# A change to a kernel

A Trainium2 kernel in raw Bass. Each change is traced through the code before it is run; then its result is given, and at the end why.

## The inputs

From the reference program:

~~~python
D_MODEL = 1024
BATCH = 1
SEQ = 1024
DEPTH = 1
MIX_WIDTH = D_MODEL
POOL_WINDOWS = (2, 4, 8, 16)
N_POOL_GROUPS = 4
POOL_WIDTH = D_MODEL // 4
POOL_GROUP = POOL_WIDTH // N_POOL_GROUPS
CONV_WIDTH = D_MODEL // 4
CONV_HEADS = 4
CONV_K = 3
HEAD_DIM = 64
N_Q_HEADS = (D_MODEL // 2) // HEAD_DIM
N_KV_HEADS = 2
GQA_GROUP = N_Q_HEADS // N_KV_HEADS
Q_WIDTH = N_Q_HEADS * HEAD_DIM
KV_WIDTH = N_KV_HEADS * HEAD_DIM
WINDOW = 128
BLOCK = 128
IN_SIZES = (POOL_WIDTH, CONV_WIDTH, CONV_WIDTH, CONV_WIDTH, Q_WIDTH, KV_WIDTH, KV_WIDTH)
IN_WIDTH = POOL_WIDTH + 3 * CONV_WIDTH + Q_WIDTH + 2 * KV_WIDTH
D_FF = 2816
EPS = 1e-6
NEG_INF = -1e30
kernel_name = "hybrid_pool_conv_swa_sink_block"
_drawn_inputs = setup_inputs
def setup_inputs(seed: int = 0) -> dict:
    key = jax.random.key(seed)
    ks = jax.random.split(key, 16)
    f32 = jnp.float32
    def nrm(k, shape, scale):
        return jax.random.normal(k, shape, f32) * scale
    def gain(k, width):
        return 1.0 + 0.1 * jax.random.normal(k, (DEPTH, width), f32)
    return {
        "x": nrm(ks[0], (BATCH, SEQ, D_MODEL), 1.0),
        "norm_mix_pre": gain(ks[1], D_MODEL),
        "w_in": nrm(ks[2], (DEPTH, D_MODEL, IN_WIDTH), D_MODEL ** -0.5),
        "pool_w": nrm(ks[3], (DEPTH, N_POOL_GROUPS, POOL_GROUP, POOL_GROUP), POOL_GROUP ** -0.5),
        "pool_scale": gain(ks[4], POOL_WIDTH),
        "conv_w": nrm(ks[5], (DEPTH, CONV_K, CONV_WIDTH), CONV_K ** -0.5),
        "attn_sinks": nrm(ks[6], (DEPTH, N_Q_HEADS), 0.5),
        "w_o": nrm(ks[7], (DEPTH, MIX_WIDTH, D_MODEL), MIX_WIDTH ** -0.5),
        "norm_mix_post": gain(ks[8], D_MODEL),
        "norm_ffn_pre": gain(ks[9], D_MODEL),
        "ffn_w_up": nrm(ks[10], (DEPTH, D_MODEL, 2 * D_FF), D_MODEL ** -0.5),
        "ffn_conv_w": nrm(ks[11], (DEPTH, CONV_K, 2 * D_FF), CONV_K ** -0.5),
        "ffn_conv_b": nrm(ks[12], (DEPTH, 2 * D_FF), 0.02),
        "ffn_w_down": nrm(ks[13], (DEPTH, D_FF, D_MODEL), D_FF ** -0.5),
        "norm_ffn_post": gain(ks[14], D_MODEL),
    }
def setup_inputs(seed=0):
    import zlib
    import numpy as np
    out = dict(_drawn_inputs(seed))
    spreads = {}
    factors = {'attn_sinks': 8.0, 'ffn_conv_b': 3.532}
    for name, (base, spread) in spreads.items():
        noise = np.random.default_rng([zlib.crc32(name.encode()), seed]).standard_normal(out[name].shape)
        drawn = base * np.exp(spread * noise) if base else spread * noise
        out[name] = __import__('jax').numpy.asarray(drawn.astype(out[name].dtype))
    for name, factor in factors.items():
        out[name] = (out[name] * factor).astype(out[name].dtype)
    return out
~~~

## The kernel

This version passes the check below. Parts that the changes do not touch are left out, as marked.

~~~python
from contextlib import ExitStack
import concourse.bass as bass
import numpy as np
from concourse import mybir
F32 = mybir.dt.float32
F32R = mybir.dt.float32r
U32 = mybir.dt.uint32
ALU = mybir.AluOpType
ACT = mybir.ActivationFunctionType
AX = mybir.AxisListType
P = 128
SEQ = 1024
DM = 1024
KD = DM // P
NT = SEQ // P
HALF = 512
IN_W = 1792
NIN = IN_W // P
DFF = 2816
NF = DFF // P
# ... lines 21 to 23 left out
QK_SCALE = HD ** -0.5
# ... lines 25 to 27 left out
RAW = 4
SPLIT = 2
W_O0 = NIN
UP0 = W_O0 + KD
DOWN0 = UP0 + 2 * NF
IN_ORDER = (12, 13, 8, 9, 10, 11, 0, 1, 4, 6, 2, 5, 7, 3)
UNIT = [(b, kv) for kv in range(2) for b in range(3)]
UNIT += [(b, kv) for b in range(3, NT) for kv in range(2)]
UNITS = len(UNIT)
# ... lines 37 to 43 stand in the diff
                 (3, 0, False), (4, 4, False))
STEPS = 7 * HK
# ... lines 46 to 51 left out
def build(nc, consts, x, norm_mix_pre, w_in, pool_w, pool_scale, conv_w, attn_sinks, w_o,
# ... lines 53 to 58 left out
    s_dram = {i: nc.dram_tensor(f"s{i}_dram", (HK * P, HALF), F32, kind="Internal").ap()
# ... lines 60 to 68 left out
    with ctx:
        def alloc(stack, name, shape, dt=F32):
            return stack.enter_context(nc.sbuf_tensor(name, shape, dt))
        def sem(name):
            return ctx.enter_context(nc.semaphore(name))
# ... lines 74 to 85 left out
        wraw = alloc(ctx, "wraw", [P, RAW, DM])
        whi = alloc(ctx, "whi", [P, SPLIT, DM], F32R)
        wlo = alloc(ctx, "wlo", [P, SPLIT, DM], F32R)
# ... lines 89 to 100 left out
        h2hi = alloc(h2, "h2hi", [P, NT, KD, P], F32R)
        h2lo = alloc(h2, "h2lo", [P, NT, KD, P], F32R)
# ... lines 103 to 151 left out
        r_hi = [alloc(x2_, f"r_hi{i}", [P, 4, 4, P], F32R) for i in range(4)]
        r_lo = [alloc(x2_, f"r_lo{i}", [P, 4, 4, P], F32R) for i in range(4)]
        w2hi = alloc(x2_, "w2hi", [P, 2, DM], F32R)
        w2lo = alloc(x2_, "w2lo", [P, 2, DM], F32R)
        w_sums = alloc(x2_, "w_sums", [P, 4, HALF])
        yg = alloc(x2_, "yg", [P, 2, SEQ])
        yv = alloc(x2_, "yv", [P, 2, SEQ])
# ... lines 159 to 161 left out
        r_full = [alloc(x2a, f"r_full{i}", [P, 4, HALF]) for i in range(4)]
        x2a.close()
        x3_ = ExitStack()
# ... lines 165 to 170 stand in the diff
        def banks(b, n=2):
            return ps[:, b:b + n, :].rearrange("p b c -> p (b c)")
# ... lines 173 to 180 left out
        def conv_tap(j, c):
            at = 4 * NF + 2 + 2 * j + c
            return par_a[:, at:at + 1]
        def ffn_tap(j, f):
            return par_b[:, bass.ds(f, 1)] if j == 2 else par_a[:, bass.ds(2 * NF * j + f, 1)]
        def ffn_bias(f):
            return par_b[:, bass.ds(2 * NF + f, 1)]
# ... lines 188 to 195 left out
        landed = [sem(f"w_landed{i}") for i in range(RAW)]
# ... lines 197 to 202 left out
        w_summed = sem("down_weight_blocks_added")
        down_landed = [sem(f"down_landed{i}") for i in range(RAW)]
# ... lines 205 to 207 left out
        w_split = sem("w_split")
# ... lines 209 to 218 left out
        ht_split = sem("ht_split")
# ... lines 220 to 248 left out
        wo_norm = sem("wo_normed")
        x2_ready = sem("x2_ready")
# ... lines 251 to 256 stand in the diff
        summed = sem("weight_sums_made")
        u_rounded = sem("weight_entries_rounded")
# ... lines 259 to 262 left out
        yg_started = sem("gate_started")
        yv_started = sem("value_started")
        silu_done = sem("silu_done")
        up_freed = sem("up_convolved")
        act_ready = sem("act_ready")
        sum_ready = sem("act_sum_ready")
# ... lines 269 to 284 left out
        def turn_banks(i):
            return (4 + 2 * (i % 2) if i < NT else 2 + 4 * (i % 2)), 2
# ... lines 287 to 293 left out
        def buffer_saved(engine, p):
            engine.wait_ge(act_saved[p % 2], saved(p))
            if p >= HK:
                engine.wait_ge(act_added[p % 2], added(p))
        def sum_saved_of(engine, p):
            if p < HK:
                engine.wait_ge(sum_saved, 48 * (p + 1))
            else:
# ... lines 302 to 324 stand in the diff
            return b, b + 1, b + 2, b + 3
        @block.sync
        def _(sp):
            def buffer_free(n):
                if not isinstance(n, int) or n >= RAW:
                    sp.wait_ge(w_split, n - RAW + 1)
            def load_in(n):
                c = IN_ORDER[n]
                buffer_free(n)
                sp.dma_start(wraw[:, n % RAW, :].rearrange("p (k c) -> p k c", k=KD),
                             w_in_v[:, :, c * P:(c + 1) * P]).then_inc(landed[n % RAW], 16)
            def load_wo(k):
                n = W_O0 + k
                buffer_free(n)
                sp.dma_start(wraw[:, n % RAW, :], w_o[0, k * P:(k + 1) * P, :])\
                  .then_inc(landed[n % RAW], 16)
            def load_up(n, slot, pair, val):
                buffer_free(n)
                sp.dma_start(wraw[:, slot, :].rearrange("p (k c) -> p k c", k=KD),
                             w_up_v[:, :, bass.ds(pair * P + val * DFF, P)])\
                  .then_inc(landed[slot], 16)
            def load_step(s):
                i, k = divmod(s, HK)
                if s < RAW:
                    sp.wait_ge(u_split, 4 * (SEVEN - 2 + s // 2) + 4)
                else:
                    sp.wait_ge(d_split, s - RAW + 1)
# ... lines 352 to 357 left out
                if s == 2 * HK:
# ... lines 359 to 362 left out
                    sp.wait_ge(w_summed, 16 * 4)
                near, far = slice(k * P, (k + 1) * P), slice((HK + k) * P, (HK + k + 1) * P)
                act_src, w_src = {
                    1: (act_dram[near, 0:HALF], w_down[near, 0:HALF]),
                    2: (act_dram[far, 0:HALF], w_down[far, 0:HALF]),
                    3: (act_dram[far, HALF:], s_dram[4][near, :]),
                    4: (r_dram[4][near, :], w_down[far, HALF:]),
                    5: (r_dram[5][near, :], s_dram[1][near, :]),
                    6: (r_dram[6][near, :], s_dram[2][near, :]),
                    7: (r_dram[7][near, :], s_dram[3][near, :])}[DOWN_PRODUCTS[i][0]]
                raw = step_raw(s)
                sp.dma_start(wraw[:, raw, 0:HALF], act_src).then_inc(down_landed[raw], 16)
                sp.dma_start(wraw[:, raw, HALF:], w_src).then_inc(down_landed[raw], 16)
# ... lines 376 to 388 stand in the diff
                if p < HK:
                    sp.dma_start(act_dram[rows, 0:HALF], yv[:, j, 0:HALF]).then_inc(act_saved[j], 16)
                    sp.dma_start(r_dram[7][rows, :], yv[:, j, HALF:]).then_inc(act_saved[j], 16)
                    sp.wait_ge(sum_ready, p + 1)
                    for i in (5, 6, 4):
                        sp.dma_start(r_dram[i][rows, :], act_sum).then_inc(sum_saved, 16)
                else:
                    sp.dma_start(act_dram[rows, :], yv[:, j, :]).then_inc(act_saved[j], 16)
# ... lines 397 to 413 left out
            sp.dma_start(par_rows[0:4 * NF, 0, :], taps[0:4 * NF, :]).then_inc(params_in, 16)
# ... lines 415 to 430 left out
            for k in range(KD):
                load_wo(k)
            sp.wait_ge(pv_done, UNITS)
            sp.wait_ge(mix_conv, 3)
            sp.wait_ge(pool_out, 2)
# ... lines 436 to 442 stand in the diff
                sp.dma_start(x2_dram[t * P:(t + 1) * P, :], x2b[:, t % 2, :])\
                  .then_inc(x2_saved[t % 2], 16)
                if t < NT - 1:
                    sp.dma_start(xres[:, :], x_d[(t + 1) * P:(t + 2) * P, :])\
                      .then_inc(xres_in, 16)
# ... lines 448 to 454 stand in the diff
            for s in range(RAW):
                load_step(s)
            save_act(NF - 3)
            save_act(NF - 2)
            for s in range(RAW, 2 * RAW):
                load_step(s)
            save_act(NF - 1)
            for s in range(2 * RAW, STEPS):
# ... lines 463 to 483 left out
        def _(pool):
# ... lines 485 to 487 left out
            def root(i, seen):
                pool.wait_ge(squared, seen)
                pool.tensor_scalar(meansq[:, i:i + 1], sumsq[:, i:i + 1], 1.0 / DM, EPS,
                                   ALU.mult, ALU.add).then_inc(ms_ready, 1)
# ... lines 492 to 501 left out
            pool.wait_ge(ht_split, NT)
            for buf in (pool_u, sum_a, sum_b):
                pool.memset(buf[:, 0:PAD], 0.0).then_inc(pads, 1)
            for i, (d, k) in ((1, (1, 0)), (3, (0, 0)), (2, (0, 0)), (4, (0, 1))):
                pool.dma_start(s_dram[i][:, :], w_down_blocks[d, k]).then_inc(w_copied, 16)
            pool.wait_ge(w_copied, 16 * 4)
            pool.dma_start(s_dram[1][:, :], w_down_blocks[1, 1], accum_op=ALU.add)\
                .then_inc(w_summed, 16)
            pool.dma_start(s_dram[3][:, :], w_down_blocks[1, 0], accum_op=ALU.add)\
                .then_inc(w_summed, 16)
            pool.wait_ge(w_summed, 32)
            pool.dma_start(s_dram[2][:, :], s_dram[1][:, :], accum_op=ALU.add,
                           max_dma_last_dim=4 * HALF).then_inc(w_summed, 16)
            for i in range(NT, 3 * NT):
                root(i, i + 1)
            def whole_quarter(i, out):
                hi, lo = (block_of(h, i).rearrange("p t k c -> p t (k c)") for h in (h2hi, h2lo))
                pool.tensor_tensor(r_full[out][:, :, :], hi, lo, ALU.add).then_inc(quartered, 1)
            def sum_weights(q):
                pair = PLAIN + q
# ... lines 522 to 528 stand in the diff
                                   raw[:, 2:3, :].broadcast_to([P, 2, HALF]), ALU.add)\
                    .then_inc(summed, 1)
                pool.wait_ge(summed, 3 * q + 1)
                pool.tensor_tensor(w_sums[:, 2, :], w_sums[:, 1, :], raw[:, 0, :], ALU.add)\
                    .then_inc(summed, 1)
# ... lines 534 to 548 stand in the diff
                pool.wait_ge(act_ready, p + 1)
                pool.wait_ge(act_saved[k % 2], saved(k))
                pool.wait_ge(sum_saved, 48 * (k + 1))
                for i in (7, 6):
                    pool.dma_start(r_dram[i][rows, :], yv[:, j, HALF:], accum_op=ALU.add)\
                        .then_inc(act_added[j], 16)
                pool.wait_ge(sum_ready, p + 1)
# ... lines 556 to 561 stand in the diff
            add_act(NF - 1)
            for t in range(4):
                root(3 * NT + t, 3 * NT + 1 + t)
            for t in range(4):
                i = 3 * NT + 4 + t
                pool.wait_ge(squared, 3 * NT + 8 + t + 1)
                pool.tensor_tensor(sumsq[:, i:i + 1], half_sums[:, 2 * t:2 * t + 1],
                                   half_sums[:, 2 * t + 1:2 * t + 2], ALU.add)\
                    .then_inc(halves_added, 1)
                pool.wait_ge(halves_added, t + 1)
                pool.tensor_scalar(meansq[:, i:i + 1], sumsq[:, i:i + 1], 1.0 / DM, EPS,
                                   ALU.mult, ALU.add).then_inc(ms_ready, 1)
# ... lines 574 to 577 left out
        def _(act):
            def round_weight(base, q, hi, slot):
                n = base + RAW * q
                act.wait_ge(landed[base % RAW], 16 * (base // RAW + 1 + q))
                act.activation(hi[:, slot, :], wraw[:, base % RAW, :], ACT.Copy)\
                   .then_inc(w_rounded, 1)
            def round_ring(n):
                r = n if n < W_O0 else n - KD
                if r >= SPLIT:
                    act.wait_ge(proj_done, use_of[r - SPLIT] + 1 + (r - SPLIT == NIN - 1))
                round_weight(n, 0, whi, r % SPLIT)
            def square_x(t):
                act.wait_ge(xin_in[t % 3], 16 * (t // 3 + 1))
                if t >= 2:
                    act.wait_ge(turned, t - 1)
                act.activation(hrow_a[:, t % 2, :], xin[:, t % 3, :], ACT.Square,
# ... lines 594 to 599 stand in the diff
            square_x(1)
            round_ring(0)
# ... lines 602 to 604 left out
            round_ring(1)
# ... lines 606 to 622 left out
            act.activation(v_chan, take(1), ACT.Copy).then_inc(v_ready, 1)
# ... lines 624 to 639 left out
            def exps(u):
# ... lines 641 to 643 left out
                for i in range(4):
                    act.activation(prob[:, u % 2, i, :], s_sb[:, u % 2, i, :], ACT.Exp,
                                   bias=small[:, u % 2, 1, i:i + 1], scale=QK_SCALE,
# ... lines 647 to 673 left out
            def start_conv(c):
                act.wait_ge(conv_v, c + 1)
                act.activation(gate_y[:, :], conv_in[:, :], ACT.Copy,
                               scale=conv_tap(2, c)).then_inc(conv_y, 1)
# ... lines 678 to 697 left out
            def round_mix(t):
# ... lines 699 to 701 left out
                act.activation(mhi[t % 2][:, 4:8, :].rearrange("p (v k) c -> p v (k c)", v=2),
                               mix_att[:, t, :, 0:2, :].rearrange("p v k c -> p v (k c)"),
                               ACT.Copy).then_inc(mix_rounded, 1)
# ... lines 705 to 722 left out
            for t in range(NT):
# ... lines 724 to 727 left out
                act.activation(x2b[:, t % 2, :], banks(src), ACT.Square,
# ... lines 729 to 731 left out
                if t >= 1:
                    round_h(NT + t - 1, h2hi)
                act.wait_ge(x2_ready, t + 1)
# ... lines 735 to 769 stand in the diff
                before = 4 * q + i - RING
                if before >= 0:
                    act.wait_ge(seven_done, 7 * (before // 4) + ENTRY_LAST[before % 4])
                elif (4 * q + i) % RING >= 2:
# ... lines 774 to 780 stand in the diff
                    act.wait_ge(summed, 3 * q + (1 if i == 1 else 3))
                    src = w_sums[:, 0:2, :] if i == 1 else w_sums[:, 2:4, :]
                out = entry(q, i, False)
                act.activation(out[:, 0:1, :] if i == 3 else out, src, ACT.Copy)\
                   .then_inc(u_rounded, 1)
            def keep(q, which):
# ... lines 787 to 795 stand in the diff
                act.activation(out, ps[:, (v0, g1, v0)[which], :], ACT.Copy).then_inc(kept, 1)
            def start_gate(q):
                pair = PLAIN + q
                act.wait_ge(seven_done, 7 * q + 6)
                act.wait_ge(folded, 3 * q + 3)
                act.activation(yg[:, pair % 2, :], banks(4 * (pair % 2)), ACT.Identity,
                               bias=ffn_bias(pair), scale=ffn_tap(2, pair)).then_inc(yg_started, 1)
            def start_value(q):
                pair = PLAIN + q
                act.wait_ge(seven_done, 7 * q + 7)
                act.wait_ge(folded, 3 * q + 3)
                act.activation(yv[:, pair % 2, :], banks(4 * (pair % 2) + 2), ACT.Identity,
                               bias=neg_bias[:, pair:pair + 1], scale=ffn_tap(2, pair + NF))\
                   .then_inc(yv_started, 1)
            def round_step(s):
                i = s // HK
                before = s - DOWN_RING
                if s < 2:
                    act.wait_ge(seven_done, 7 * (SEVEN - 2) + 6 + s)
                elif s < 4:
                    act.wait_ge(seven_done, 7 * (SEVEN - 1) + 2 + s)
                elif s < DOWN_RING:
                    act.wait_ge(seven_done, 7 * SEVEN)
# ... lines 819 to 822 left out
                act.wait_ge(down_landed[step_raw(s)], 32 * (s // RAW + 1))
                hi, raw = step_place(s, False), wraw[:, step_raw(s), :]
                if i == NEGATED:
                    act.activation(hi[:, 0:HALF], raw[:, 0:HALF], ACT.Copy, scale=-1.0)
                    act.activation(hi[:, HALF:], raw[:, HALF:], ACT.Copy).then_inc(d_rounded, 1)
                else:
                    act.activation(hi, raw, ACT.Copy).then_inc(d_rounded, 1)
            def copy_product(i, t):
                out = {0: ffb[:, t, 0:HALF], 1: ffa[:, t, 0:HALF], 3: ffa[:, t, HALF:]}[i]
                act.wait_ge(bank_done, 4 * i + t + 1)
                act.activation(out, ps[:, t, :], ACT.Copy).then_inc(part_copied, 1)
            def square(src, total, seen):
                if seen > 0:
                    act.wait_ge(squared, 3 * NT + seen)
                act.activation(src[1], src[0], ACT.Square, accum_out=total).then_inc(squared, 1)
# ... lines 838 to 862 stand in the diff
                else:
                    for s in range(4):
                        round_step(s)
                start_gate(q)
            start_value(SEVEN - 1)
            start_silu(NF - 1)
# ... lines 869 to 884 left out
        def _(dve):
            steps = [0]
            def finish_step(instruction):
                instruction.then_inc(dve_step, 1)
                steps[0] = steps[0] + 1
                dve.wait_ge(dve_step, steps[0])
            def low_weight(base, q, hi, lo, slot):
                n = base + RAW * q
                dve.wait_ge(w_rounded, n + 1)
                dve.tensor_tensor(lo[:, slot, :], wraw[:, base % RAW, :], hi[:, slot, :],
                                  ALU.subtract).then_inc(w_split, 1)
            def low_ring(n):
                r = n if n < W_O0 else n - KD
                low_weight(n, 0, whi, wlo, r % SPLIT)
            def norm_x(t):
# ... lines 900 to 902 left out
                dve.scalar_tensor_tensor(hrow_a[:, t % 2, :], xin[:, t % 3, :], rstd[:, t:t + 1],
                                         gain_a[:, :], ALU.mult, ALU.mult)\
                   .then_inc(hrow_ready, 1)
            def low_h(i, hi, lo):
                dve.wait_ge(ht_rounded, i + 1)
                flat = "p k c -> p (k c)"
# ... lines 909 to 914 stand in the diff
            low_h(0, hhi, hlo)
            low_h(1, hhi, hlo)
            norm_x(2)
            low_ring(1)
# ... lines 919 to 941 left out
            dve.tensor_copy(par_a[:, :], ps[:, 6, 0:4 * NF + 8]).then_inc(par_ok, 1)
            dve.tensor_copy(par_b[:, :], ps[:, 7, 0:4 * NF]).then_inc(par_ok, 1)
# ... lines 944 to 1082 left out
            def low_mix(t):
                dve.wait_ge(mix_rounded, t + 1)
                dve.tensor_tensor(mlo[t % 2][:, 0:4, :], mix_pc[:, t, :, :],
                                  mhi[t % 2][:, 0:4, :], ALU.subtract)
                parts = [m[t % 2][:, 4:8, :].rearrange("p (v k) c -> p v (k c)", v=2)
                         for m in (mlo, mhi)]
                dve.tensor_tensor(parts[0], mix_att[:, t, :, 0:2, :]
                                  .rearrange("p v k c -> p v (k c)"), parts[1], ALU.subtract)\
                   .then_inc(mix_split, 1)
# ... lines 1092 to 1094 left out
            for c in range(2):
                dve.wait_ge(proj_done, NIN + 1 + c)
                gate_conv(1, banks(0), slice(4 * c, 4 * c + 4))
                if c == 0:
                    low_mix(0)
                    low_wo(0)
                    low_mix(1)
            for k in range(1, KD):
                low_wo(k)
            dve.wait_ge(gains_mix_in, 32)
            for t in range(NT):
                rows = x2b[:, t % 2, :]
                i = NT + 2 * t
# ... lines 1108 to 1125 stand in the diff
                                                   y[:, 1:], ALU.mult, ALU.add))
                dve.scalar_tensor_tensor(y[:, 2:], src[:, :SEQ - 2], ffn_tap(0, f), y[:, 2:],
                                         ALU.mult, ALU.add).then_inc(up_freed, 1)
            def low_step(s):
                dve.wait_ge(d_rounded, s + 1)
                hi, lo, raw = step_place(s, False), step_place(s, True), wraw[:, step_raw(s), :]
                if s // HK == NEGATED:
                    dve.scalar_tensor_tensor(lo[:, 0:HALF], raw[:, 0:HALF], -1.0, hi[:, 0:HALF],
# ... lines 1134 to 1136 left out
                else:
                    dve.tensor_tensor(lo, raw, hi, ALU.subtract).then_inc(d_split, 1)
            def gate_taps(p):
                dve.wait_ge(yg_started, p + 1)
                add_taps(yg[:, p % 2, :], banks(4 * (p % 2)), p)
            def value_taps(p):
                dve.wait_ge(yv_started, p + 1)
                add_taps(yv[:, p % 2, :], banks(4 * (p % 2) + 2), p + NF)
            def gate_value(p, sign):
                dve.wait_ge(up_freed, 2 * p + 2)
                dve.wait_ge(silu_done, p + 1)
                y, g = yv[:, p % 2, :], yg[:, p % 2, :]
                near, far = slice(0, HALF), slice(HALF, SEQ)
                if p < HK:
                    dve.scalar_tensor_tensor(y[:, near], y[:, near], sign, g[:, near],
                                             ALU.mult, ALU.mult)
                    dve.scalar_tensor_tensor(y[:, far], y[:, far], -sign, g[:, far],
                                             ALU.mult, ALU.mult).then_inc(act_ready, 1)
                else:
                    dve.scalar_tensor_tensor(y, y, sign, g, ALU.mult, ALU.mult)\
                       .then_inc(act_ready, 1)
                dve.wait_ge(act_ready, p + 1)
                if p >= 1:
# ... lines 1160 to 1179 stand in the diff
                hi, lo = entry(q, i, False), entry(q, i, True)
                raw = raw_blocks(PLAIN + q)
                if i == 0:
                    src = raw[:, 0:2, :]
# ... lines 1184 to 1190 stand in the diff
                pair = PLAIN + q
                g0, g1, v0, v1 = pair_banks(pair)
                dve.wait_ge(seven_done, 7 * q + 4 + which)
                dve.wait_ge(kept, 3 * q + 1 + which)
# ... lines 1195 to 1227 stand in the diff
                    low_entry(q + 1, 2)
                    fold(q, 1)
                    low_entry(q + 1, 3)
                else:
                    fold(q, 0)
# ... lines 1233 to 1241 left out
            def add_product(i, t):
                left, right = ffb[:, t, 0:HALF], ffb[:, t, HALF:]
                dve.wait_ge(bank_done, 4 * i + t + 1)
                if i == 2:
                    dve.wait_ge(part_copied, t + 1)
                    dve.tensor_tensor(right, ps[:, 4 + t, :], left, ALU.add).then_inc(part_added, 1)
                elif i == 4:
# ... lines 1249 to 1253 left out
                    dve.scalar_tensor_tensor(ps[:, 4 + t, :], right, -1.0, ffa[:, t, HALF:],
                                             ALU.mult, ALU.subtract).then_inc(part_added, 1)
                else:
                    dve.tensor_tensor(left, ps[:, t, :], left, ALU.add).then_inc(part_added, 1)
            def finish_tile(t):
# ... lines 1259 to 1263 left out
                dve.tensor_tensor(ob[:, t, :], ob[:, t, :], x2f[:, t, :], ALU.add).then_inc(final, 1)
# ... lines 1265 to 1289 left out
        def _(pe):
# ... lines 1291 to 1361 left out
            def score(u):
# ... lines 1363 to 1374 left out
                for e in range(2):
                    for g in range(2):
                        at = g * 2 * P + (first - b + 1) * P
# ... lines 1378 to 1418 left out
            for u in range(SLOTS):
# ... lines 1420 to 1424 left out
                if c == 0:
                    set_free(use_of[n])
                    pe.wait_ge(w_split, n + 1)
# ... lines 1428 to 1446 left out
            def first_two_tiles():
                for k in range(KD // 2):
                    pe.wait_ge(w_split, W_O0 + k + 1)
# ... lines 1450 to 1457 left out
                for t in range(2):
                    for k in range(KD // 2, KD):
                        if t == 0:
                            pe.wait_ge(w_split, W_O0 + k + 1)
                        last = out_channels(t, (k,))
                    last.then_inc(wo_done, 1)
            def out_project(t, ks):
                if ks[0] == 0:
                    pe.wait_ge(mix_split, t + 1)
                    pe.wait_ge(wo_norm, t - 1)
                last = out_channels(t, ks)
                if ks[-1] == KD - 1:
                    last.then_inc(wo_done, 1)
            def turn_x2(t):
                if t == 0:
                    pe.wait_ge(conv_v, 2)
                elif t == 1:
# ... lines 1475 to 1485 stand in the diff
                turn_x2(t - 1)
            def up(i, c, ks=range(KD)):
                return channels(2 * (i % 4) + c, i % 2, h2hi, h2lo, half_of(c), ks)
            pe.wait_ge(wo_norm, NT - 1)
            pe.wait_ge(ht_split, NT + 4)
            pe.wait_ge(w_split, UP0 + 1)
# ... lines 1492 to 1509 stand in the diff
                acc = ps[:, bank, :].rearrange("p (t c) -> p t c", t=4)
                for k in range(4):
                    w = slice(k * P, (k + 1) * P)
                    last = product(acc, w_hi[:, half, w], w_lo[:, half, w], hi[:, :, k, :],
                                   lo[:, :, k, :], fresh and k == 0, k == 3, True)
                last.then_inc(seven_done, 1)
# ... lines 1516 to 1533 stand in the diff
                if q == 0:
                    pe.wait_ge(r_split, 4)
                pe.wait_ge(folded, 3 * q + 2)
                seventh(q, 7, 3, 0, r_hi[3], r_lo[3], v0, False)
            def down_free(i, t):
                if i in (0, 2) and t == 0:
                    pe.wait_ge(up_freed, 2 * NF - (i == 0) * 2)
# ... lines 1541 to 1546 left out
            for i, (_, bank, fresh) in enumerate(DOWN_PRODUCTS):
# ... lines 1548 to 1550 left out
                for ks in groups:
                    for t in range(4):
# ... lines 1553 to 1555 left out
                        for k in ks:
# ... lines 1557 to 1559 left out
                            hi, lo = step_place(s, False), step_place(s, True)
# ... lines 1561 to 1569 left out
def shape_constants():
    at = np.arange(P)
# ... lines 1572 to 1592 left out
~~~

## The check

Each version is built for the chip and then run in the instruction-level simulator with its race detector on. The run must end, and the outputs must be finite and agree with the reference within bounds. A version can fail by a data race, a semaphore race, a deadlock, NaN or inf, wrong values, a read of memory that it has not written, or a refusal by the build. The simulator fills memory that was never written with NaN and refuses most reads of bytes that still belong to an earlier tile. The race detector takes semaphore waits and drains, with what follows from them, as order. Queue order serves between TensorE's matmuls and transposes, except in the row-tile case below; on another engine it does not order a compute instruction's write after an earlier compute instruction's read, whatever the distance. It also counts as data races, when nothing orders them, two engines on one PSUM bank and 32-partition quadrant, reads included; two matmuls from different row tiles of one tiling mode into one bank and quadrant; and two Pool instructions in which different Q7 cores both read or both write the same 16 partitions, the cores being counted from each operand's start partition. A wait on an engine's compute instruction covers its earlier compute instructions. Most reads of SBUF or PSUM bytes last written under another tensor's name are refused, padding included.

## Change 1, to the kernel above

~~~diff
--- before.py
+++ after.py
@@ -37,7 +37,7 @@
 SLOT0 = 5
 SLOTS = 2 * (NIN - SLOT0)
 POOL_SLOT = (8, 10)
-PLAIN = 3
+PLAIN = 1
 SEVEN = NF - PLAIN
 HK = NF // 2
 DOWN_PRODUCTS = ((1, 0, True), (2, 0, False), (7, 4, True), (5, 0, True), (6, 0, False),
@@ -165,6 +165,9 @@
         dhi = alloc(x3_, "dhi", [P, 2, DM], F32R)
         dlo = alloc(x3_, "dlo", [P, 2, DM], F32R)
         x3_.close()
+        r_raw = {0: wraw[:, 0:2, :].rearrange("p s (h c) -> p (s h) c", h=2),
+                 2: wraw[:, 2:4, :].rearrange("p s (h c) -> p (s h) c", h=2),
+                 1: r_full[1][:, :, :], 3: r_full[3][:, :, :]}
         act_sum = cst[:, 0:HALF]
         v_chan = pool_d[:, 1, :]
         ps = ctx.enter_context(nc.psum_tensor("ps", [P, 8, HALF], F32))
@@ -251,6 +254,7 @@
         up_done = sem("up_done")
         neg_ready = sem("neg_bias_ready")
         quartered = sem("h2_quarters_added")
+        r_taken = sem("h2_differences_taken_from_psum")
         r_made = sem("h2_differences_made")
         r_rounded = sem("h2_differences_rounded")
         r_split = sem("h2_differences_split")
@@ -302,23 +306,25 @@
                 engine.wait_ge(sum_added, 16 * (p + 1 - HK))
         def step_place(s, lo):
             at = s % DOWN_RING
-            return (((wlo if lo else whi), (w2lo if lo else w2hi), (dlo if lo else dhi))[at // 2])[:, at % 2, :]
+            return (((w2lo if lo else w2hi), (wlo if lo else whi), (dlo if lo else dhi))[at // 2])[:, at % 2, :]
         def step_raw(s):
-            return (DOWN0 + s) % RAW
+            return (DOWN0 + s + 2) % RAW
+        def up_slot(n):
+            return n % RAW if n < UP0 + 2 else (n + 2) % RAW
         def block_of(hi, i):
             tiles, ks = ((slice(0, 4), slice(0, 4)), (slice(0, 4), slice(4, 8)),
-                         (slice(4, 8), slice(4, 8)), (slice(4, 8), slice(0, 4)))[i]
+                         (slice(4, 8), slice(4, 8)))[i]
             return hi[:, tiles, ks, :]
         def entry(q, i, lo):
             at = (4 * q + i) % RING
             if at < 2:
                 return (w2lo if lo else w2hi)[:, at, :].rearrange("p (h c) -> p h c", h=2)
             if at < 4:
-                t = 4 + 2 * (at - 2)
-                return (h2lo if lo else h2hi)[:, t:t + 2, 0:4, :].rearrange("p t k c -> p t (k c)")
-            return (wlo if lo else whi)[:, at - 4, :].rearrange("p (h c) -> p h c", h=2)
+                return (wlo if lo else whi)[:, at - 2, :].rearrange("p (h c) -> p h c", h=2)
+            t = 4 + 2 * (at - 4)
+            return (h2lo if lo else h2hi)[:, t:t + 2, 0:4, :].rearrange("p t k c -> p t (k c)")
         def raw_blocks(pair):
-            s = (UP0 + 2 * pair) % RAW
+            s = up_slot(UP0 + 2 * pair)
             return wraw[:, s:s + 2, :].rearrange("p s (h c) -> p (s h) c", h=2)
         def pair_banks(pair):
             b = 4 * (pair % 2)
@@ -376,13 +382,15 @@
             def load_pair(p):
                 for val in range(2):
                     n = UP0 + 2 * p + val
-                    if p - 2 < PLAIN:
-                        sp.wait_ge(w_split, n - RAW + 1)
+                    if p <= 2:
+                        sp.wait_ge(r_split, p)
+                        if p == 2:
+                            sp.wait_ge(r_made, 1)
                     else:
                         sp.wait_ge(u_split, 4 * (p - 2 - PLAIN) + 4)
-                    sp.dma_start(wraw[:, n % RAW, :].rearrange("p (k c) -> p k c", k=KD),
+                    sp.dma_start(wraw[:, up_slot(n), :].rearrange("p (k c) -> p k c", k=KD),
                                  w_up_v[:, :, p * P + val * DFF:(p + 1) * P + val * DFF])\
-                      .then_inc(landed[n % RAW], 16)
+                      .then_inc(landed[up_slot(n)], 16)
             def save_act(p):
                 sp.wait_ge(act_ready, p + 1)
                 rows, j = slice(p * P, (p + 1) * P), p % 2
@@ -436,7 +444,7 @@
             sp.dma_start(gain_b[:, :], norm_ffn_pre.broadcast_to([P, DM]))\
               .then_inc(gains_mix_in, 16)
             sp.dma_start(xres[:, :], x_d[0:P, :]).then_inc(xres_in, 16)
-            for n in range(UP0, UP0 + RAW):
+            for n in range(UP0, UP0 + 2):
                 load_up(n, n % RAW, (n - UP0) // 2, (n - UP0) % 2)
             for t in range(NT):
                 sp.wait_ge(x2_ready, t + 1)
@@ -448,7 +456,7 @@
             sp.wait_ge(hrow_ready, 2 * NT)
             sp.dma_start(gain_a[:, :], norm_ffn_post.broadcast_to([P, DM]))\
               .then_inc(gain_out_in, 16)
-            for p in range(2, NF):
+            for p in range(1, NF):
                 load_pair(p)
                 if p >= 3:
                     save_act(p - 3)
@@ -522,7 +530,7 @@
                 raw = raw_blocks(pair)
                 for val in range(2):
                     n = UP0 + 2 * pair + val
-                    pool.wait_ge(landed[n % RAW], 16 * (n // RAW + 1))
+                    pool.wait_ge(landed[up_slot(n)], 16 * (n // RAW + 1))
                 if q >= 1:
                     pool.wait_ge(u_split, 4 * q - 1)
                 pool.tensor_tensor(w_sums[:, 0:2, :], raw[:, 0:4:3, :],
@@ -534,15 +542,12 @@
                 pool.wait_ge(summed, 3 * q + 2)
                 pool.tensor_tensor(w_sums[:, 3, :], w_sums[:, 2, :], raw[:, 1, :], ALU.add)\
                     .then_inc(summed, 1)
-            pool.wait_ge(ht_split, 2 * NT)
             pool.wait_ge(wo_done, NT)
             for q in x2_saved:
                 pool.wait_ge(q, 16 * NT // 2)
-            for i, out in ((0, 0), (3, 2), (2, 1), (1, 3)):
-                whole_quarter(i, out)
-            pool.wait_ge(w_summed, 48)
-            pool.dma_start(s_dram[4][:, :], s_dram[2][:, :], accum_op=ALU.add,
-                           max_dma_last_dim=4 * HALF).then_inc(w_summed, 16)
+            whole_quarter(1, 3)
+            pool.wait_ge(ht_split, 2 * NT)
+            whole_quarter(2, 1)
             def add_act(p):
                 k, j = p - HK, p % 2
                 rows = slice(k * P, (k + 1) * P)
@@ -556,6 +561,10 @@
                 pool.dma_start(r_dram[4][rows, :], act_sum, accum_op=ALU.add).then_inc(sum_added, 16)
             for q in range(SEVEN):
                 sum_weights(q)
+                if q == 5:
+                    pool.wait_ge(w_summed, 48)
+                    pool.dma_start(s_dram[4][:, :], s_dram[2][:, :], accum_op=ALU.add,
+                                   max_dma_last_dim=4 * HALF).then_inc(w_summed, 16)
                 if PLAIN + q - 2 >= HK:
                     add_act(PLAIN + q - 2)
             add_act(NF - 2)
@@ -594,6 +603,12 @@
                                accum_out=sumsq[:, t:t + 1]).then_inc(squared, 1)
             def round_h(i, hi):
                 act.wait_ge(turned, i + 1)
+                if NT <= i < NT + 4:
+                    act.wait_ge(w_split, W_O0 + KD)
+                    act.activation(r_raw[0][:, i - NT, :], ps[:, turn_banks(i)[0], :], ACT.Copy)
+                elif i >= NT + 4:
+                    act.wait_ge(w_split, UP0 + 2)
+                    act.activation(r_raw[2][:, i - NT - 4, :], ps[:, turn_banks(i)[0], :], ACT.Copy)
                 act.activation(hi[:, i % NT, :, :].rearrange("p k c -> p (k c)"),
                                banks(*turn_banks(i)), ACT.Copy).then_inc(ht_rounded, 1)
             square_x(0)
@@ -735,35 +750,28 @@
                 act.activation(hrow_c[:, :], x2b[:, t % 2, :], ACT.Square,
                                accum_out=sumsq[:, NT + 2 * t + 1:NT + 2 * t + 2])\
                    .then_inc(squared, 1)
-                if t in (4, 5):
-                    round_ring(UP0 + t - 4)
+                if t in (3, 4):
+                    round_ring(UP0 + t - 3)
             round_h(2 * NT - 1, h2hi)
-            def plain_step(p):
-                j = p % 2
-                act.wait_ge(up_done, 2 * p + 1)
-                if p + 1 < PLAIN:
-                    round_weight(UP0 + 2 * p + 2, 0, whi, 0)
-                if p >= 2:
-                    act.wait_ge(act_ready, p - 1)
-                act.activation(yg[:, j, :], banks(4 * j), ACT.Identity, bias=ffn_bias(p),
-                               scale=ffn_tap(2, p)).then_inc(yg_started, 1)
-                act.wait_ge(up_done, 2 * p + 2)
-                if p + 1 < PLAIN:
-                    round_weight(UP0 + 2 * p + 3, 0, whi, 1)
-                if p >= 2:
-                    buffer_saved(act, p - 2)
-                    act.wait_ge(sum_ready, p - 1)
-                act.activation(yv[:, j, :], banks(4 * j + 2), ACT.Identity,
-                               bias=ffn_bias(p + NF), scale=ffn_tap(2, p + NF))\
-                   .then_inc(yv_started, 1)
-                start_silu(p)
+            def start_plain(p, val):
+                act.wait_ge(up_done, 2 * p + val + 1)
+                if val == 0:
+                    act.activation(yg[:, p % 2, :], banks(4 * (p % 2)), ACT.Identity,
+                                   bias=ffn_bias(p), scale=ffn_tap(2, p)).then_inc(yg_started, 1)
+                else:
+                    act.activation(yv[:, p % 2, :], banks(4 * (p % 2) + 2), ACT.Identity,
+                                   bias=ffn_bias(p + NF), scale=ffn_tap(2, p + NF))\
+                       .then_inc(yv_started, 1)
             def start_silu(p):
                 act.wait_ge(up_freed, 2 * p + 1)
                 act.activation(yg[:, p % 2, :], yg[:, p % 2, :], ACT.Silu).then_inc(silu_done, 1)
             def round_difference(i):
-                act.wait_ge(r_made, i + 1)
+                if i in (0, 2):
+                    act.wait_ge(r_taken, 4)
+                else:
+                    act.wait_ge(r_made, 1 + i // 2)
                 act.activation(r_hi[i][:, :, :, :].rearrange("p t k c -> p (t k c)"),
-                               r_full[i][:, :, :].rearrange("p t c -> p (t c)"),
+                               r_raw[i].rearrange("p t c -> p (t c)"),
                                ACT.Copy).then_inc(r_rounded, 1)
             def round_entry(q, i):
                 pair = PLAIN + q
@@ -774,7 +782,7 @@
                     act.wait_ge(up_done, 2 * PLAIN)
                 if i in (0, 3):
                     n = UP0 + 2 * pair + (i == 3)
-                    act.wait_ge(landed[n % RAW], 16 * (n // RAW + 1))
+                    act.wait_ge(landed[up_slot(n)], 16 * (n // RAW + 1))
                     raw = raw_blocks(pair)
                     src = raw[:, 0:2, :] if i == 0 else raw[:, 3:4, :]
                 else:
@@ -787,9 +795,9 @@
                 pair = PLAIN + q
                 g0, g1, v0, v1 = pair_banks(pair)
                 act.wait_ge(seven_done, 7 * q + which + 1)
-                if which == 0:
+                if which == 0 and pair >= 2:
                     act.wait_ge(act_ready, pair - 1)
-                if which == 2:
+                if which == 2 and pair >= 2:
                     buffer_saved(act, pair - 2)
                     act.wait_ge(sum_ready, pair - 1)
                 out = (yg[:, pair % 2, 0:HALF], yg[:, pair % 2, HALF:], yv[:, pair % 2, 0:HALF])[which]
@@ -838,25 +846,28 @@
             for q in x2_saved:
                 act.wait_ge(q, 16 * NT // 2)
             act.wait_ge(neg_ready, 1)
-            plain_step(0)
-            plain_step(1)
+            round_difference(2)
             round_difference(0)
+            start_plain(0, 0)
             round_entry(0, 0)
-            round_entry(0, 1)
             round_difference(1)
-            plain_step(2)
-            round_difference(2)
-            round_entry(0, 2)
-            round_entry(0, 3)
+            for i in range(1, 4):
+                round_entry(0, i)
             round_difference(3)
+            keep(0, 0)
+            start_plain(0, 1)
+            keep(0, 1)
+            keep(0, 2)
+            start_silu(0)
             for q in range(SEVEN):
                 if q >= 1:
                     start_value(q - 1)
                     start_silu(PLAIN + q - 1)
                 if q + 1 < SEVEN:
                     round_entry(q + 1, 0)
-                for which in range(3):
-                    keep(q, which)
+                if q >= 1:
+                    for which in range(3):
+                        keep(q, which)
                 if q + 1 < SEVEN:
                     for i in range(1, 4):
                         round_entry(q + 1, i)
@@ -909,6 +920,12 @@
                 dve.tensor_tensor(lo[:, i % NT, :, :].rearrange(flat), banks(*turn_banks(i)),
                                   hi[:, i % NT, :, :].rearrange(flat), ALU.subtract)\
                    .then_inc(ht_split, 1)
+                if i >= NT + 4:
+                    t, b = i - NT - 4, turn_banks(i)[0]
+                    dve.tensor_tensor(r_raw[0][:, t, :], r_raw[0][:, t, :], ps[:, b, :],
+                                      ALU.subtract)
+                    dve.tensor_tensor(r_raw[2][:, t, :], ps[:, b + 1, :], r_raw[2][:, t, :],
+                                      ALU.subtract).then_inc(r_taken, 1)
             norm_x(0)
             norm_x(1)
             low_ring(0)
@@ -1108,18 +1125,20 @@
                 dve.wait_ge(rstd_ready, i + 1)
                 dve.scalar_tensor_tensor(rows, banks(wo_bank(t)), rstd[:, i:i + 1], gain_a[:, :],
                                          ALU.mult, ALU.mult).then_inc(wo_norm, 1)
+                if t == 0:
+                    low_mix(2)
                 dve.wait_ge(wo_norm, t + 1)
                 dve.wait_ge(xres_in, 16 * (t + 1))
                 dve.tensor_tensor(rows, rows, xres[:, :], ALU.add).then_inc(x2_ready, 1)
-                if t + 2 < NT:
+                if 0 < t < NT - 2:
                     low_mix(t + 2)
                 if t >= 1:
                     low_h(NT + t - 1, h2hi, h2lo)
                 dve.wait_ge(rstd_ready, i + 2)
                 dve.scalar_tensor_tensor(hrow_c[:, :], rows, rstd[:, i + 1:i + 2], gain_b[:, :],
                                          ALU.mult, ALU.mult).then_inc(hrow_ready, 1)
-                if t in (4, 5):
-                    low_ring(UP0 + t - 4)
+                if t in (3, 4):
+                    low_ring(UP0 + t - 3)
             low_h(2 * NT - 1, h2hi, h2lo)
             def add_taps(y, src, f):
                 finish_step(dve.scalar_tensor_tensor(y[:, 1:], src[:, :SEQ - 1], ffn_tap(1, f),
@@ -1160,20 +1179,11 @@
                     sum_saved_of(dve, p - 1)
                 dve.tensor_tensor(act_sum, y[:, far], y[:, near],
                                   ALU.add if p < HK else ALU.subtract).then_inc(sum_ready, 1)
-            def plain_step(p):
-                if p + 1 < PLAIN:
-                    low_weight(UP0 + 2 * p + 2, 0, whi, wlo, 0)
-                gate_taps(p)
-                if p + 1 < PLAIN:
-                    low_weight(UP0 + 2 * p + 3, 0, whi, wlo, 1)
-                value_taps(p)
-                gate_value(p, 1.0)
-            def made(i):
-                return r_full[i][:, :, :]
             def low_difference(i):
-                dve.wait_ge(r_rounded, i + 1)
-                dve.tensor_tensor(r_lo[i][:, :, :, :].rearrange("p t k c -> p t (k c)"), made(i),
-                                  r_hi[i][:, :, :, :].rearrange("p t k c -> p t (k c)"),
+                dve.wait_ge(r_rounded, {2: 1, 0: 2, 1: 3, 3: 4}[i])
+                dve.tensor_tensor(r_lo[i][:, :, :, :].rearrange("p t k c -> p (t k c)"),
+                                  r_raw[i].rearrange("p t c -> p (t c)"),
+                                  r_hi[i][:, :, :, :].rearrange("p t k c -> p (t k c)"),
                                   ALU.subtract).then_inc(r_split, 1)
             def low_entry(q, i):
                 dve.wait_ge(u_rounded, 4 * q + i + 1)
@@ -1184,7 +1194,7 @@
                 elif i == 3:
                     src, hi, lo = raw[:, 3:4, :], hi[:, 0:1, :], lo[:, 0:1, :]
                 else:
-                    dve.wait_ge(summed, 3 * q + 3)
+                    dve.wait_ge(summed, 3 * q + (1 if i == 1 else 3))
                     src = w_sums[:, 2 * i - 2:2 * i, :]
                 dve.tensor_tensor(lo, src, hi, ALU.subtract).then_inc(u_split, 1)
             def fold(q, which):
@@ -1195,33 +1205,33 @@
                 part = (yg[:, pair % 2, 0:HALF], yg[:, pair % 2, HALF:], yv[:, pair % 2, 0:HALF])[which]
                 dve.tensor_tensor(ps[:, (g0, v1, g1)[which], :], ps[:, (g0, v0, g1)[which], :], part,
                                   ALU.add).then_inc(folded, 1)
-            plain_step(0)
+            low_difference(2)
+            low_difference(0)
             dve.wait_ge(quartered, 2)
-            dve.tensor_tensor(made(0), made(0), made(2), ALU.subtract).then_inc(r_made, 1)
-            plain_step(1)
+            dve.scalar_tensor_tensor(r_raw[1], r_raw[0], -1.0, r_raw[1], ALU.mult, ALU.subtract)\
+               .then_inc(r_made, 1)
             dve.wait_ge(r_made, 1)
-            dve.wait_ge(quartered, 3)
-            finish_step(dve.tensor_tensor(made(2), made(1), made(2), ALU.subtract))
-            dve.scalar_tensor_tensor(made(1), made(0), -1.0, made(1), ALU.mult, ALU.subtract)\
+            dve.scalar_tensor_tensor(r_raw[3], r_raw[1], -1.0, r_raw[3], ALU.mult, ALU.subtract)\
                .then_inc(r_made, 1)
-            low_difference(0)
             low_entry(0, 0)
+            low_difference(1)
             low_entry(0, 1)
-            dve.wait_ge(r_made, 2)
-            dve.wait_ge(quartered, 4)
-            dve.scalar_tensor_tensor(made(3), made(1), -1.0, made(3), ALU.mult, ALU.subtract)\
-               .then_inc(r_made, 2)
-            low_difference(1)
-            plain_step(2)
-            low_difference(2)
             low_entry(0, 2)
             low_entry(0, 3)
             low_difference(3)
+            gate_taps(0)
+            value_taps(0)
+            gate_value(0, 1.0)
             for q in range(SEVEN):
                 if q >= 1:
                     value_taps(PLAIN + q - 1)
                     gate_value(PLAIN + q - 1, -1.0)
-                if q + 1 < SEVEN:
+                if q == 0:
+                    fold(q, 0)
+                    fold(q, 1)
+                    for i in range(4):
+                        low_entry(q + 1, i)
+                elif q + 1 < SEVEN:
                     low_entry(q + 1, 0)
                     low_entry(q + 1, 1)
                     fold(q, 0)
@@ -1475,11 +1485,13 @@
                     pe.wait_ge(pv_out, UNITS)
                 else:
                     pe.wait_ge(ht_split, NT + t - 1)
+                if t >= 6:
+                    pe.wait_ge(r_taken, t - 5)
                 turn(NT + t, hrow_c[:, :])
             first_two_tiles()
-            out_project(2, range(0, 3))
+            out_project(2, range(0, 4))
             turn_x2(0)
-            out_project(2, range(3, KD))
+            out_project(2, range(4, KD))
             turn_x2(1)
             for t in range(3, NT):
                 out_project(t, range(KD))
@@ -1492,18 +1504,13 @@
             up(0, 0)
             pe.wait_ge(ht_split, 2 * NT - 1)
             pe.wait_ge(w_split, UP0 + 2)
+            pe.wait_ge(r_taken, 3)
             up(1, 0, range(0, 2))
             turn_x2(NT - 1)
             up(1, 0, range(2, KD))
             pe.wait_ge(ht_split, 2 * NT)
             up(0, 1).then_inc(up_done, 1)
             up(1, 1).then_inc(up_done, 1)
-            for i in range(2, 2 * PLAIN):
-                pe.wait_ge(w_split, UP0 + i + 1)
-                if i >= 4:
-                    pe.wait_ge(up_freed, i - 3)
-                up(i, 0)
-                up(i, 1).then_inc(up_done, 1)
             def seventh(q, s, i, half, hi, lo, bank, fresh):
                 pe.wait_ge(u_split, 4 * q + i + 1)
                 w_hi, w_lo = entry(q, i, False), entry(q, i, True)
@@ -1516,18 +1523,19 @@
             for q in range(SEVEN):
                 pair = PLAIN + q
                 g0, g1, v0, v1 = pair_banks(pair)
-                pe.wait_ge(up_freed, 2 * pair - 2)
+                if q == 0:
+                    pe.wait_ge(r_taken, 4)
+                else:
+                    pe.wait_ge(up_freed, 2 * pair - 2)
                 seventh(q, 1, 0, 0, block_of(h2hi, 0), block_of(h2lo, 0), v0, True)
                 if q == 0:
-                    pe.wait_ge(r_split, 1)
+                    pe.wait_ge(r_split, 2)
                 seventh(q, 2, 1, 1, r_hi[0], r_lo[0], g1, True)
                 if q == 0:
-                    pe.wait_ge(r_split, 2)
+                    pe.wait_ge(r_split, 3)
                 pe.wait_ge(kept, 3 * q + 1)
                 seventh(q, 3, 2, 0, r_hi[1], r_lo[1], v0, False)
                 seventh(q, 4, 0, 1, block_of(h2hi, 1), block_of(h2lo, 1), g0, True)
-                if q == 0:
-                    pe.wait_ge(r_split, 3)
                 pe.wait_ge(kept, 3 * q + 3)
                 seventh(q, 5, 1, 0, r_hi[2], r_lo[2], v0, False)
                 seventh(q, 6, 2, 1, block_of(h2hi, 2), block_of(h2lo, 2), g1, False)
~~~

### Trace

1. The diff, hunk by hunk.
- `PLAIN` 3 to 1, so `SEVEN` is 21.
- `r_raw` names four differences: 0 and 2 in `wraw` slots 0,1 and 2,3; 1 and 3 in `r_full[1]`, `r_full[3]`. New semaphore `r_taken`.
- `step_place` swaps `w2` and `w`; `step_raw` and `up_slot` shift slots; `block_of` loses block 3; `entry` reorders the ring.
- SP: `load_pair` starts at 1 with new waits; two early up loads instead of four.
- Pool: two quarters instead of four; the `s_dram[4]` add moves to q == 5.
- ACT: `round_h` copies PSUM into `r_raw`; up rings at t 3,4; new prologue.
- DVE: `low_h` forms two differences; `low_mix(2)` moves; new prologue and q == 0 branch.
- PE: waits on `r_taken`; the plain loop goes; `r_split` counts change.

2. Raw slots and `landed`. UP0 = 22. n = 22,23 use slots 2,3; n = 24,25 use 2,3; 26,27 use 0,1; 28,29 use 2,3. Slot 2 has held n = 2,6,10,14,18,22, so n = 24 is its seventh load and 16*(24//4+1) = 112 agrees. n = 26 is slot 0's seventh after 0..20: 112 again. n = 28 is slot 2's eighth: 128. The last pair, n = 64,65, lands in 2,3, and pair 20 in 0,1. `step_raw(s)` is s % 4; steps 0,1 wait u_split 4*19+4 (pair 20), steps 2,3 wait for q = 20. These match.

3. Can ACT overwrite live raw weights? `round_h` for i = 8..11 waits w_split 22, so w_o entries 20,21 in slots 0,1 are rounded and split. For i = 12..15 it waits 24, after `low_ring(23)` at DVE t = 4. ACT reaches i = 12 at t = 5, having issued `round_ring(23)` at t = 4. No cycle. SP loads 24,25 only after r_split 1.

4. Algebra. `turn_banks(i)[0]` holds k 0..3 and the next bank k 4..7. `r_raw[0][t]` is Q0 for tile t, then minus tile 4+t: Q0-Q3. `r_raw[2]` becomes Q2-Q3. `whole_quarter(2, 1)` puts Q2 in r_full[1], and the DVE makes -(Q0-Q3)-Q2; `r_raw[3]` is -r1-Q1. The removed `made` lines gave the same four. The views flatten to 2048 contiguous floats; each new DVE operation has one PSUM input.

5. PSUM reuse. The new reads follow the `ht_split` increment, so the old wait alone would leave them uncovered. `turn_x2(6)` waits r_taken 1 (tile 4, banks 2,3); `turn_x2(7)` waits 2 (tile 5, banks 6,7). `up(1, 0)` writes bank 2 after r_taken 3 (tile 6). Seventh q = 0 uses banks 4..7 after r_taken 4. ACT's extra copy precedes `ht_rounded`, which the DVE waits on. DVE t = 7 performs `low_h(14)` before tile 7 is turned, so r_taken 3 does not wait on that turn.

6. Does the DVE read its own differences safely? ACT's `round_difference(2)` and `(0)` wait r_taken 4, and `low_difference` waits r_rounded 1 and 2, which closes the DVE write-to-read path. The r_raw[1] operation follows these and quartered 2; the fourth waits r_made 1. Rounding order 2,0,1,3 matches the map {2:1,0:2,1:3,3:4} and PE waits r_split 2, 3, 4; index 2 is covered.

7. `load_pair(1)` overwrites r_raw[2] after r_split 1: both its readers are done. `load_pair(2)` overwrites r_raw[0] after r_split 2 and r_made 1, which covers its third reader. `load_pair(3)` waits u_split 4; that includes entry 2, which waited summed 3, so all Pool sums have read the pair.

8. Entry ring. The old and new layouts both fit RING = 6. q = 0 entries 2,3 take `whi` slots 0,1 after up_done 2. q = 1 entries 0,1 take block 3 of h2, which the ups have finished and Pool no longer reads. At the end q = 19 entries 2,3 are 78,79, positions 0,1 (w2), last used by products 6 and 7; steps 0,1 wait 7*19+6 and +7. q = 20 entries 0,1 are 80,81, positions 2,3 (`whi`), last used by products 4,5; steps 2,3 wait +4,+5. The swap in `step_place` is what makes this fit.

9. Prologue cycles. ACT: differences 2,0; gate of pair 0; entry 0; difference 1; entries 1..3; difference 3; keep 0; value of pair 0; keeps 1,2; SiLU. Keep 2 needs seven_done 3: u_split 3 and r_split 3, both issued by the DVE before it blocks on `yv_started`. Entry 1 needs summed 1, which Pool reaches after both quarters. SiLU needs up_freed 1, and `gate_taps(0)` depends only on the first start and earlier entries. In the loop at q = 0, ACT entry (1,3) needs product 5, which needs kept 3: done. Product 7 needs folded 2, and the DVE issues folds 0 and 1 before `low_entry(1, i)`. q = 1 on PE waits up_freed 2, pair 0's taps, before reusing banks 0..3.

10. `low_entry` with i == 1 now waits summed 3q+1, the instruction writing `w_sums[0:2]`. Pool rewrites that only at u_split 4q-1, after entry 2 of q-1. Closed.

11. `keep` skips its waits only for pair 1, whose yg/yv slots 1 have no previous pair. Pair 2 waits act_ready 1, pair 0's save and sum_ready 1. SP reaches `save_act(0)` after u_split 4, already reachable.

12. `low_mix(2)` before `x2_ready`: ACT must round mix 2 before waiting x2_ready 1. After that wait only the square and ring lines stand, so the rounding call sits earlier. Tile 0's mix operands are free, since rstd for tile 0 follows its wo_done. Later calls t = 1..5 give mixes 3..7.

13. Pool's `whole_quarter(1, 3)` now precedes the ht_split 16 wait. Its inputs are tiles 0..3: wo_done 8 follows `turn_x2(5)` on PE, which waited ht_split 12, so the data is ready. Its output bytes, `r_full[3]`, may once have belonged to another phase's tensor. x2_saved covers the saves, and Pool's `root(23)` covers ACT's last square; the DVE's last norm and the last turn are not covered. The allocations deciding an overlap are left out, so this stays a risk, not a finding. ACT writes to `r_hi` follow r_taken 4, and `w_sums` follows ht_split 16.

14. The `s_dram[4]` add at q == 5 still waits w_summed 48 and comes before `add_act`, first at q = 12. SP waits 64 before reading it. No cycle is visible.

15. Weighing: slots, counts, signs, banks and cycles all close. The riskiest new access is the early copy of h2 rows into `wraw`, closed by `act.wait_ge(w_split, W_O0 + KD)` and `UP0 + 2`, with PSUM reuse closed by `pe.wait_ge(r_taken, t - 5)`. The remaining doubt is the overlay under `r_full[3]`, where a data race would be the likeliest failure. The version is expected to pass.

Verdict before the run: it passes the check (chance of passing: 77 in 100).

### Result

The version passed the check. It also gave the right result on a Trainium2 chip.

## Why change 1 passed

A near version failed with a data race:

~~~text
RaceCondition: Single-core race (core 0)
WRITE(wraw) without proper synchronization with prior op READ(wraw) which is DVE instruction #283, but this WRITE is only synchronized with DVE instructions through #281. The current op is SDMA packets on HWDGE queue of SP (qSPDynamicHW) engines 0,1,2,3,4,5,6,7,8,9,10,11,12,13,14,15 (#59 on engine 0).
[cut]
~~~

From that version to this one (the hunks that bear on the fault; 5 others are left out):

~~~diff
--- before.py
+++ after.py
@@ -309,5 +309,7 @@
             return (((w2lo if lo else w2hi), (wlo if lo else whi), (dlo if lo else dhi))[at // 2])[:, at % 2, :]
         def step_raw(s):
-            return (DOWN0 + s) % RAW
+            return (DOWN0 + s + 2) % RAW
+        def up_slot(n):
+            return n % RAW if n < UP0 + 2 else (n + 2) % RAW
         def block_of(hi, i):
             tiles, ks = ((slice(0, 4), slice(0, 4)), (slice(0, 4), slice(4, 8)),
@@ -383,9 +385,11 @@
                     if p <= 2:
                         sp.wait_ge(r_split, p)
+                        if p == 2:
+                            sp.wait_ge(r_made, 1)
                     else:
                         sp.wait_ge(u_split, 4 * (p - 2 - PLAIN) + 4)
-                    sp.dma_start(wraw[:, n % RAW, :].rearrange("p (k c) -> p k c", k=KD),
+                    sp.dma_start(wraw[:, up_slot(n), :].rearrange("p (k c) -> p k c", k=KD),
                                  w_up_v[:, :, p * P + val * DFF:(p + 1) * P + val * DFF])\
-                      .then_inc(landed[n % RAW], 16)
+                      .then_inc(landed[up_slot(n)], 16)
             def save_act(p):
                 sp.wait_ge(act_ready, p + 1)
@@ -1177,5 +1181,5 @@
                                   ALU.add if p < HK else ALU.subtract).then_inc(sum_ready, 1)
             def low_difference(i):
-                dve.wait_ge(r_rounded, {0: 1, 2: 2, 1: 3, 3: 4}[i])
+                dve.wait_ge(r_rounded, {2: 1, 0: 2, 1: 3, 3: 4}[i])
                 dve.tensor_tensor(r_lo[i][:, :, :, :].rearrange("p t k c -> p (t k c)"),
                                   r_raw[i].rearrange("p t c -> p (t c)"),
@@ -1202,6 +1206,6 @@
                 dve.tensor_tensor(ps[:, (g0, v1, g1)[which], :], ps[:, (g0, v0, g1)[which], :], part,
                                   ALU.add).then_inc(folded, 1)
+            low_difference(2)
             low_difference(0)
-            low_difference(2)
             dve.wait_ge(quartered, 2)
             dve.scalar_tensor_tensor(r_raw[1], r_raw[0], -1.0, r_raw[1], ALU.mult, ALU.subtract)\
~~~

The risky place is `r_raw[0]`, which borrows `wraw` slots 0 and 1. It has three late readers: ACT's rounding, `low_difference(0)` and the DVE's `scalar_tensor_tensor(r_raw[1], r_raw[0], ...)`.

In the near version pair 1 (n = 24, 25) went to `n % RAW` = 0, 1. Its wait was `sp.wait_ge(r_split, p)` with p = 1, and the first `r_split` came from `low_difference(0)`. The third reader came after `low_difference(2)`, so nothing held the load behind it. The message says the DMA write is ordered through DVE #281 while #283 still reads `wraw`. Those are likely `low_difference(0)` and the `r_raw[1]` operation, since `low_difference(2)` reads slots 2 and 3, which pair 1 does not touch.

Now `up_slot` sends pair 1 to slots 2, 3. `low_difference(2)` runs first, so `r_split` 1 frees them. Pair 2 takes slots 0, 1 after `r_split` 2 and `sp.wait_ge(r_made, 1)`, which the third reader increments.

The deciding rule, from the check and the message, is that a DMA write must be ordered after every earlier read, and a wait covers only instructions up to the one that increments. Two `r_split` increments without the `r_made` wait: not run.

The trace in hindsight. The forecast was right. Step 7 decided it: it gives `load_pair(1)` only `r_raw[2]`, and names `r_made` 1 as covering the third reader of `r_raw[0]`. Step 6 supports it with the order 2, 0, 1, 3. Recounted: the seventh load of slots 0 and 2 gives 112, the eighth of slot 2 gives 128. Step 15 ranked the early copy into `wraw` as riskiest, whereas the near run points to the refill of those slots. Step 8 took `RING` = 6, step 12 placed the call that rounds mix 2, and step 13 left the bytes under `r_full[3]` open, all on left-out lines. The simulator pass settles that overlay for the checker.

To carry over. When scratch values borrow a DMA ring's slots, list every reader of each slot, including later arithmetic on the same values, and check that the refill's wait reaches the last of them rather than only the first consumer's increment.
